# DeltaNet 16×16 block inversion: source rows spread through a DRAM round trip instead of selector matmuls, with the blocks laid out column-major and the aux slots renumbered

A Trainium2 kernel in raw Bass, reviewed for correctness before it was run.

## The reference

~~~python
import jax, jax.numpy as jnp
from jax import lax
import numpy as np
D_MODEL = 2048
BATCH = 1
SEQ = 256
DEPTH = 2
N_MEM = 256
HEAD_DIM = 128
N_MEM_HEADS = 4
MEM_W = N_MEM_HEADS * HEAD_DIM
MIX_W = D_MODEL - MEM_W
DN_HEADS = MIX_W // HEAD_DIM
DN_CHUNK = 64
CONV_W = 5
GM_GROUPS = MIX_W // HEAD_DIM
GM_CHUNK = 128
FFN_HIDDEN = 4 * D_MODEL
N_MIXERS = 2
N_DN_LAYERS = (DEPTH + 1) // 2
N_GM_LAYERS = DEPTH // 2
DN_IN = 4 * MIX_W + 4 * DN_HEADS + MEM_W
GM_IN = 2 * MIX_W + MEM_W
RMS_EPS = 1e-6
L2_EPS = 1e-6
kernel_name = "bidir_hybrid_deltanet_gmlp_memxattn"
def rmsnorm(x, g):
    x32 = x.astype(jnp.float32)
    y = x32 * lax.rsqrt(jnp.mean(jnp.square(x32), axis=-1, keepdims=True) + RMS_EPS)
    return (y * g.astype(jnp.float32)).astype(x.dtype)
def l2norm(x):
    x32 = x.astype(jnp.float32)
    return x32 * lax.rsqrt(jnp.sum(jnp.square(x32), axis=-1, keepdims=True) + L2_EPS)
def centred_depthwise_conv(x, w):
    c = x.shape[-1]
    return lax.conv_general_dilated(
        x, w[:, None, :].astype(x.dtype), window_strides=(1,),
        padding=[(CONV_W // 2, CONV_W // 2)],
        dimension_numbers=("NWC", "WIO", "NWC"), feature_group_count=c)
def chunk_gated_delta(q, k, v, g, beta):
    b_, s_, h_, dk = q.shape
    dv = v.shape[-1]
    n_ch, c = s_ // DN_CHUNK, DN_CHUNK
    def blocks(t):
        return jnp.moveaxis(t.reshape((b_, n_ch, c, h_) + t.shape[3:]), 3, 1)
    q, k, v, g, beta = blocks(q), blocks(k), blocks(v), blocks(g), blocks(beta)
    gc = jnp.cumsum(g, axis=-1)
    incl = jnp.tril(jnp.ones((c, c), dtype=bool))
    strict = jnp.tril(jnp.ones((c, c), dtype=bool), -1)
    diff = gc[..., :, None] - gc[..., None, :]
    decay = jnp.exp(jnp.where(incl, diff, -jnp.inf))
    kb = k * beta[..., None]
    a_low = jnp.where(strict, jnp.einsum("bhnid,bhnjd->bhnij", kb, k) * decay, 0.0)
    lower = a_low + jnp.eye(c, dtype=a_low.dtype)
    rhs = jnp.concatenate([v * beta[..., None], kb * jnp.exp(gc)[..., None]], axis=-1)
    sol = lax.linalg.triangular_solve(lower, rhs, left_side=True, lower=True,
                                      unit_diagonal=True)
    u, w = sol[..., :dv], sol[..., dv:]
    attn = jnp.einsum("bhnid,bhnjd->bhnij", q, k) * decay
    q_dec = q * jnp.exp(gc)[..., None]
    g_last = gc[..., -1:]
    k_dec = k * jnp.exp(g_last - gc)[..., None]
    chunk_decay = jnp.exp(g_last)[..., None]
    xs = tuple(jnp.moveaxis(t, 2, 0) for t in (u, w, q_dec, k_dec, attn, chunk_decay))
    def step(state, inp):
        u_n, w_n, qd_n, kd_n, at_n, cd_n = inp
        v_new = u_n - jnp.einsum("bhck,bhkv->bhcv", w_n, state)
        o = (jnp.einsum("bhck,bhkv->bhcv", qd_n, state)
             + jnp.einsum("bhij,bhjv->bhiv", at_n, v_new))
        state = state * cd_n + jnp.einsum("bhck,bhcv->bhkv", kd_n, v_new)
        return state, o
    state0 = jnp.zeros((b_, h_, dk, dv), jnp.float32)
    _, o = lax.scan(step, state0, xs)
    return jnp.transpose(o, (1, 0, 3, 2, 4)).reshape(b_, s_, h_, dv)
def deltanet_mixer(xn, w_in, conv_w, a_log, dt_bias, out_g):
    b_, s_, _ = xn.shape
    h_ = DN_HEADS
    proj = xn @ w_in
    qkv, z, a, bt, q_mem = jnp.split(
        proj, [3 * MIX_W, 4 * MIX_W, 4 * MIX_W + 2 * h_, 4 * MIX_W + 4 * h_], axis=-1)
    qkv = jax.nn.silu(centred_depthwise_conv(qkv, conv_w))
    q, k, v = jnp.split(qkv, 3, axis=-1)
    q = l2norm(q.reshape(b_, s_, h_, HEAD_DIM)) * (HEAD_DIM ** -0.5)
    k = l2norm(k.reshape(b_, s_, h_, HEAD_DIM))
    v = v.reshape(b_, s_, h_, HEAD_DIM).astype(jnp.float32)
    g = -jnp.exp(a_log.reshape(-1).astype(jnp.float32)) * jax.nn.softplus(
        a.astype(jnp.float32) + dt_bias.reshape(-1).astype(jnp.float32))
    beta = jax.nn.sigmoid(bt.astype(jnp.float32))
    o_f = chunk_gated_delta(q, k, v, g[..., :h_], beta[..., :h_])
    flip = lambda t: jnp.flip(t, axis=1)
    o_b = flip(chunk_gated_delta(flip(q), flip(k), flip(v),
                                 flip(g[..., h_:]), flip(beta[..., h_:])))
    o = rmsnorm(o_f + o_b, out_g) * jax.nn.silu(
        z.reshape(b_, s_, h_, HEAD_DIM).astype(jnp.float32))
    return o.reshape(b_, s_, MIX_W).astype(xn.dtype), q_mem
def spatial_gating_mixer(xn, w_in, v_g, w_s, b_s):
    b_, s_, _ = xn.shape
    proj = xn @ w_in
    u, v, q_mem = jnp.split(proj, [MIX_W, 2 * MIX_W], axis=-1)
    u = jax.nn.gelu(u)
    v = rmsnorm(jax.nn.gelu(v), v_g)
    v = v.reshape(b_, s_ // GM_CHUNK, GM_CHUNK, GM_GROUPS, HEAD_DIM)
    sg = (jnp.einsum("gij,bnjge->bnige", w_s.astype(v.dtype), v)
          + b_s.T[None, None, :, :, None].astype(v.dtype))
    return u * sg.reshape(b_, s_, MIX_W), q_mem
def memory_attention(q_mem, mem_n, w_kv):
    b_, s_, _ = q_mem.shape
    kv = mem_n @ w_kv
    k, v = jnp.split(kv, 2, axis=-1)
    k = k.reshape(b_, -1, N_MEM_HEADS, HEAD_DIM).astype(jnp.float32)
    v = v.reshape(b_, -1, N_MEM_HEADS, HEAD_DIM).astype(jnp.float32)
    q = q_mem.reshape(b_, s_, N_MEM_HEADS, HEAD_DIM).astype(jnp.float32)
    scores = jnp.einsum("bshd,bmhd->bhsm", q, k) * (HEAD_DIM ** -0.5)
    p = jax.nn.softmax(scores, axis=-1)
    o = jnp.einsum("bhsm,bmhd->bshd", p, v)
    return o.reshape(b_, s_, MEM_W).astype(q_mem.dtype)
def setup_inputs(seed: int = 0) -> dict:
    key = jax.random.key(seed)
    ks = jax.random.split(key, 24)
    f32 = jnp.float32
    nrm = lambda k, shape, scale: jax.random.normal(k, shape, f32) * scale
    gain = lambda k, shape: 1.0 + 0.05 * jax.random.normal(k, shape, f32)
    dt = jnp.exp(jax.random.uniform(ks[5], (N_DN_LAYERS, 2, DN_HEADS), f32)
                 * (np.log(0.1) - np.log(0.001)) + np.log(0.001))
    return {
        "x": nrm(ks[0], (BATCH, SEQ, D_MODEL), 1.0),
        "mem": nrm(ks[1], (BATCH, N_MEM, D_MODEL), 1.0),
        "mem_norm_g": gain(ks[2], (D_MODEL,)),
        "tok_norm_g": gain(ks[3], (DEPTH, D_MODEL)),
        "dn_w_in": nrm(ks[4], (N_DN_LAYERS, D_MODEL, DN_IN), D_MODEL ** -0.5),
        "dn_conv_w": nrm(ks[6], (N_DN_LAYERS, CONV_W, 3 * MIX_W), CONV_W ** -0.5),
        "dn_a_log": jnp.log(jax.random.uniform(ks[7], (N_DN_LAYERS, 2, DN_HEADS), f32, 1.0, 16.0)),
        "dn_dt_bias": dt + jnp.log(-jnp.expm1(-dt)),
        "dn_out_norm_g": gain(ks[8], (N_DN_LAYERS, HEAD_DIM)),
        "gm_w_in": nrm(ks[9], (N_GM_LAYERS, D_MODEL, GM_IN), D_MODEL ** -0.5),
        "gm_v_norm_g": gain(ks[10], (N_GM_LAYERS, MIX_W)),
        "gm_w_s": nrm(ks[11], (N_GM_LAYERS, GM_GROUPS, GM_CHUNK, GM_CHUNK), 0.5 * GM_CHUNK ** -0.5),
        "gm_b_s": gain(ks[12], (N_GM_LAYERS, GM_GROUPS, GM_CHUNK)),
        "mem_w_kv": nrm(ks[13], (DEPTH, D_MODEL, 2 * MEM_W), D_MODEL ** -0.5),
        "tok_w_out": nrm(ks[14], (DEPTH, MIX_W + MEM_W, D_MODEL), (MIX_W + MEM_W) ** -0.5),
        "ffn_norm_g": gain(ks[15], (DEPTH, D_MODEL)),
        "ffn_w1": nrm(ks[16], (DEPTH, D_MODEL, FFN_HIDDEN), D_MODEL ** -0.5),
        "ffn_w2": nrm(ks[17], (DEPTH, FFN_HIDDEN, D_MODEL), FFN_HIDDEN ** -0.5),
        "final_norm_g": gain(ks[18], (D_MODEL,)),
    }
def reference(x, mem, mem_norm_g, tok_norm_g, dn_w_in, dn_conv_w, dn_a_log, dn_dt_bias,
              dn_out_norm_g, gm_w_in, gm_v_norm_g, gm_w_s, gm_b_s, mem_w_kv, tok_w_out,
              ffn_norm_g, ffn_w1, ffn_w2, final_norm_g):
    mem_n = rmsnorm(mem, mem_norm_g)
    h = x
    for layer in range(DEPTH):
        j = layer // N_MIXERS
        xn = rmsnorm(h, tok_norm_g[layer])
        if layer % N_MIXERS == 0:
            mix, q_mem = deltanet_mixer(xn, dn_w_in[j], dn_conv_w[j], dn_a_log[j],
                                        dn_dt_bias[j], dn_out_norm_g[j])
        else:
            mix, q_mem = spatial_gating_mixer(xn, gm_w_in[j], gm_v_norm_g[j],
                                              gm_w_s[j], gm_b_s[j])
        mo = memory_attention(q_mem, mem_n, mem_w_kv[layer])
        h = h + jnp.concatenate([mix, mo], axis=-1) @ tok_w_out[layer]
        hn = rmsnorm(h, ffn_norm_g[layer])
        h = h + jnp.square(jax.nn.relu(hn @ ffn_w1[layer])) @ ffn_w2[layer]
    return rmsnorm(h, final_norm_g)
_drawn_inputs = setup_inputs
def setup_inputs(seed=0):
    import zlib
    import numpy as np
    out = dict(_drawn_inputs(seed))
    spreads = {}
    factors = {'mem_norm_g': 8.0, 'gm_v_norm_g': 21.964, 'gm_b_s': 11.13, 'dn_out_norm_g': 3.748}
    for name, (base, spread) in spreads.items():
        noise = np.random.default_rng([zlib.crc32(name.encode()), seed]).standard_normal(out[name].shape)
        drawn = base * np.exp(spread * noise) if base else spread * noise
        out[name] = __import__('jax').numpy.asarray(drawn.astype(out[name].dtype))
    for name, factor in factors.items():
        out[name] = (out[name] * factor).astype(out[name].dtype)
    return out
~~~

## The kernel before

This version passed the check below.

Parts that the change does not touch are left out, as marked.

~~~python
from contextlib import ExitStack
from itertools import chain
import numpy as np
import concourse.bass as bass
from concourse import mybir
F32 = mybir.dt.float32
F32R = mybir.dt.float32r
ACT = mybir.ActivationFunctionType
ALU = mybir.AluOpType
AX = mybir.AxisListType
P = 128
D = 2048
SEQ = 256
HD = 128
NH = 12
MIX = NH * HD
CONV = 5
HID = 8192
NB = 512
KT = D // P
SLABS = 8
STAGE = 22528
SLOTS = 8
EPS = 1e-6
LEVELS = (16, 32, 64)
BLK = 16
HALF = P // 2
BIG = 1e30
C_ID, C_UP, C_LO, C_BIGF, C_BIGB, C_BLOCK, C_ONE, C_LEV = (0, 128, 256, 384, 512, 640, 768, 896)
C_STAT, C_MOVE, C_HEAD = (C_LEV + len(LEVELS) * HALF + n for n in (0, 2, 4))
C_DIAG, C_SIDE = C_HEAD + NH, C_HEAD + NH + BLK
C_ALL = C_SIDE + 2 * BLK
GATE_K = 56
BLOCK_STEPS = 3 + 3 * 7 + 1
G_G, G_GC, G_EGC, G_EKD, G_BETA, G_NEG = 0, 2, 4, 6, 8, 10
G_ROWS = 12
def shape_constants():
    i = np.arange(P)
    upper = i[:, None] <= i[None, :]
    c = np.zeros((P, C_ALL), np.float32)
    c[:, C_ID:C_ID + P] = np.eye(P)
    c[:, C_UP:C_UP + P] = upper
    c[:, C_LO:C_LO + P] = upper.T
    c[:, C_BIGF:C_BIGF + P] = np.where(upper, 0.0, BIG)
    c[:, C_BIGB:C_BIGB + P] = np.where(upper.T, 0.0, BIG)
    c[:, C_BLOCK:C_BLOCK + P] = i[:, None] // BLK == i[None, :] // BLK
# ... lines 47 to 61 left out
R_KV, R_QM, R_DN = 0, 2, 3
R_OUT = (19, 58)
R_FFN = (27, 62)
R_GM = 51
B_QM, B_DN, B_GM = 2, 3, 53
B_DN1 = B_DN + 3
B_Z2 = B_DN1 + 10
LATE = ("z", "e0", "e1", "q", "k", "v")
B_OUT = (17, 60)
B_FFN = (21, 64)
MOVED = (2, 3, 3)
MOVED_BEFORE = (0, 4, 10)
PART_A = (0, 1, 6, 7, 2, 3)
PART_B = (4, 5)
A_SMALL, A_KT, A_GATE, A_ATT0, A_DN = 0, 1, 5, 9, 21
ORDER = (1, 0, 2)
DA, DD, DAV, DF, DG, DH, DB, DI = 0, 4, 6, 8, 12, 16, 18, 25
V_LEVEL, Q_LEVEL = 0, 1
DV = DI + 6 * (V_LEVEL + 1)
DQ = DI + 6 * (Q_LEVEL + 1) + 2
DFT = DI + 6 * len(LEVELS) + 4
DWV = DFT + 4
DST, DO1, DKS, DQS, DWR, DO2 = DWV + 4, DWV + 6, DWV + 8, DWV + 10, DWV + 12, DWV + 14
DN_AUX = DO2 + 2
A_DN2 = A_DN + 2 * DN_AUX
A_KT1 = A_DN2 + DD
DMA0, DMA2 = DF, DB
A_MIX0 = A_DN2 + DMA0 + 4
A_MIX0A = A_DN2 + DMA2 + 6
A_MIX0B = A_DN2 + DN_AUX + 8
A_FN0 = A_MIX0B + 2
A_TN1 = A_FN0 + 8 - 2 * MOVED[0]
A_WS = A_TN1 + 8 - 2 * MOVED[1]
A_SG = A_WS + 3
A_ATT1 = A_SG + 6
A_MIX1 = A_ATT1 + 12
A_FN1 = A_MIX1 + 6
REFILL = ((), (0,), (1,), (2,), (3,), (4,), (5,), (), (), (6, 7))
REFILL_OUT = 6 * ((),) + ((0,), (1,), (), (2,), (3, 4), (5, 6), (7,))
TURN_OUT = 7 * ((),) + ((4,), (5,), (6, 7))
EARLY_OPERANDS = ((2,), (3,), (4,), (5,), (6,), (7,)) + 3 * ((),) + REFILL[1:]
SMALL_STEP, SQUARES_STEP, RESULT_STEP, KEYS_STEP, X_SQUARES_STEP, GATE_SPLIT_STEP = 4, 8, 10, 12, 19, 21
HEAD_STEPS = 8
MIX_REFILL = ((), (0,), (1,), (2,), (3,), (), (), (), (), (4,), (5,))
N_MEM, N_X, N_FFN0, N_TOK1, N_V, N_FFN1, N_FINAL = range(7)
GN_MEM, GN_TOK, GN_FFN, GN_OUT, GN_BS = 0, 16, 48, 80, 81
N_SMALL = 93
# ... lines 109 to 114 left out
def encoder_trunk(nc, x, mem, x_columns, mem_columns, mem_gain_columns, consts, tok_norm_g, dn_w_in, dn_conv_w, dn_a_log, dn_dt_bias,
                  dn_out_norm_g, gm_w_in, gm_v_norm_g, gm_w_s, gm_b_s, mem_w_kv, tok_w_out, ffn_norm_g,
                  ffn_w1, ffn_w2, final_norm_g, out):
    ctx = ExitStack()
    sem_of = {}
    def sem(name):
        if name not in sem_of:
            sem_of[name] = ctx.enter_context(nc.semaphore(name))
        return sem_of[name]
    def sb(stack, name, shape, dt=F32):
        return stack.enter_context(nc.sbuf_tensor(name, shape, dt))
    with ctx:
        cst = sb(ctx, "cst", [P, C_ALL])
        dn = ExitStack()
        over_r1 = ExitStack()
        rounded = sb(over_r1, "rounded", [P, 4352], F32R)
        over_r1.close()
        r1 = sb(dn, "r1", [P, 6192])
        tok = sb(dn, "tok", [P, 3, 2, NB])
        kqT = sb(dn, "kqT", [P, 2, 4, SEQ])
        over_Y = ExitStack()
        g_up = sb(over_Y, "g_up", [GATE_K, 4, 4, P], F32R)
        over_Y.close()
        Y = sb(dn, "Y", [P, 2, 8, P])
        attnT = sb(dn, "attnT", [P, 2, 2, 4, P])
        state_out = sb(dn, "state_out", [P, 2, 2, NB])
        pairY = sb(dn, "pairY", [P, 2, 4, P])
        gall = sb(dn, "gall", [P, 2 * G_ROWS, NH])
        gs = sb(dn, "gs", [P, 2 * G_ROWS, 4])
# ... lines 144 to 203 left out
        banks = [ctx.enter_context(nc.psum_tensor(f"pair{i}", [P, NB], F32)) for i in range(4)]
        aux = [ctx.enter_context(nc.psum_tensor(f"aux{i}", [P, NB], F32)) for i in range(4)]
# ... lines 206 to 214 left out
        xpad = [qk_pad[:, 0], qk_pad[:, 1], v_pad]
        conv = [qk_conv[:, 0], qk_conv[:, 1], projections[:, 2 * NB:4 * NB].rearrange("p (c t) -> p c t", c=4)]
        NT = r1[:, 0:2048].rearrange("p (d m h i) -> p d m h i", d=2, m=2, h=4)
        XL = r1[:, 2048:4096].rearrange("p (d m h i) -> p d m h i", d=2, m=2, h=4)
        XoddT = r1[:, 4096:5120].rearrange("p (d c i) -> p d c i", d=2, c=4)
        XT0 = r1[:, 5120:6144].rearrange("p (m h i) -> p m h i", m=2, h=4)
        Xodd = r1[:, 5120:6144].rearrange("p (d x j) -> p d x j", d=2, x=8)
        Wmat = [XT0, XL[:, 1]]
        S = state_out[:, 0].rearrange("p d (h i) -> p d h i", h=4)
        o = state_out[:, 1]
        blk_rows = r1[:, 5120:6144].rearrange("p (d y) -> p d y", d=2)[:, :, 0:256].rearrange("p d (x c) -> p d x c", x=8)
        blk_pairs = r1[:, 5376:5888].rearrange("p (x c) -> p x c", x=16)
        blk = r1[:, 4352:4608].rearrange("p (x c) -> p x c", x=16)
        blk_term = r1[:, 4608:4864].rearrange("p (x c) -> p x c", x=16)
        chooser = rounded[:, 2048:2048 + (BLK - 2) * P].rearrange("p (k i) -> p k i", i=P)
        blk_hi = rounded[:, 3840:4096]
        blk_lo = rounded[:, 4096:4352]
        NTodd = Y[:, 0].rearrange("p (d x) i -> p d (x i)", d=2).rearrange("p d (x i) -> p d x i", x=8)
        sq = attnT[:].rearrange("p a b h i -> p (a b) h i")
        by_head = lambda t: t.rearrange("p (h i) -> p h i", h=4)
        v_new = [by_head(tok[:, 0, d]) for d in range(2)]
        kdec = [by_head(tok[:, 1, d]) for d in range(2)]
        v_tok = [by_head(tok[:, 2, m]) for m in range(2)]
        mem_cols = r1[:, 0:4096].rearrange("p (k t) -> p k t", k=KT)
        x_cols = h[:].rearrange("p m (k t) -> p (m k) t", k=KT // 2)
        early_rows = [attnT[:].rearrange("p a b h i -> p (a b h i)"), state_out[:].rearrange("p a b n -> p (a b n)")]
        early = dict(q=r1[:, 4096:5120].rearrange("p (m c) -> p m c", m=2),
                     qT=r1[:, 5120:6144].rearrange("p (h t) -> p h t", h=4),
                     prob=r1[:, 0:2048].rearrange("p (m h t) -> p m h t", m=2, h=4),
# ... lines 244 to 299 left out
        def finish(stages):
            for _ in stages:
                pass
        def pause(steps):
            for _ in range(steps):
                yield
        block = ctx.enter_context(nc.Block())
        @block.sync
        def _(sp):
            def load(w, k0, n0, B, s):
                for kt in (2 * s, 2 * s + 1):
# ... lines 311 to 314 left out
                    if not (isinstance(B, int) and 16 * B + kt < SLOTS):
                        sp.wait_ge(tile_used, B * 16 + (kt + 1 - SLOTS))
                    sp.dma_start(raw[:, kt % SLOTS], rows[:, bass.ds(n0, NB)]).then_inc(landed[kt % SLOTS], 16)
            def stream(w, n0, B, count):
                if count == 1:
# ... lines 320 to 325 left out
            def stream_ffn(layer):
                for half in range(2):
# ... lines 328 to 331 left out
                    def down(i):
                        for s in range(2 * SLABS):
                            B = i * 2 + (half * 16 + B_FFN[layer] + 8 + s // 8)
# ... lines 335 to 352 left out
            def load_small():
                for rows, k in ((tok_norm_g.rearrange("l (k p) -> (l k) p", p=P), GN_TOK),
                                (ffn_norm_g.rearrange("l (k p) -> (l k) p", p=P), GN_FFN),
                                (dn_out_norm_g, GN_OUT), (gm_b_s[0], GN_BS)):
                    n = rows.shape[0]
                    sp.dma_start(small_rows[k - KT:k - KT + n, :], rows).then_inc(sem("rows_loaded"), 16)
                sp.dma_start(conv_rows, dn_conv_w[0].rearrange("t (c p) -> (t c) p", p=P)
                             .rearrange("(a r) p -> r a p", a=2)).then_inc(sem("rows_loaded"), 16)
# ... lines 361 to 364 left out
            for s in range(SLABS):
                load_mem_pair(s)
                load(mem_w_kv[0], 0, 0, 0, s)
                if s == 3:
                    sp.dma_start(cst[:, 0:P], consts[:, 0:P]).then_inc(sem("identity_loaded"), 16)
                    load_small()
                if s in (6, 7):
# ... lines 372 to 380 left out
            sp.dma_start(wg, dn_w_in[0][:, 4 * MIX:4 * MIX + 48].rearrange("(k p) n -> p k n", p=P)
                         ).then_inc(sem("gate_weights_loaded"), 16)
            sp.dma_start(cst[:, P:], consts[:, P:]).then_inc(sem("consts_loaded"), 16)
            for s in range(SLABS):
                load(dn_w_in[0], 0, 4 * MIX + 48, B_QM, s)
# ... lines 386 to 430 left out
            sp.dma_start(ws[:], gm_w_s[0].rearrange("g i j -> i g j")).then_inc(sem("ws_loaded"), 16)
            sp.dma_start(vgain[:], gm_v_norm_g[0:1].broadcast_to([P, MIX])).then_inc(sem("vgain_loaded"), 16)
            stream(gm_w_in[0], MIX + NB, B_GM + 1, 2)
            stream(gm_w_in[0], 2 * MIX, B_GM + 3, 1)
# ... lines 435 to 447 left out
        def _(pe):
            def slab(B, s, R, parity, kt0, act_hi, act_lo, first, last):
                for k in range(2):
# ... lines 451 to 454 left out
                    for m in range(2):
# ... lines 456 to 461 left out
                        mm = pe.matmul(acc, act_lo[:, kt, tokens], w_hi[:, slot], start=False,
                                       stop=last and k == 1)
                    mm.then_inc(tile_used, 1)
            def transposes(n, pieces, rounds=0):
                may_fill(pe, n, rounds)
# ... lines 467 to 523 left out
            def gates():
# ... lines 525 to 527 left out
                for kt in range(KT):
                    mm = pe.matmul(aux[n % 4][0:96, :], wg_both[:, kt], xT[:, kt], start=kt == 0, stop=kt == KT - 1)
                mm.then_inc(aux_filled[n % 4], 1)
                yield
                drained(pe, n)
# ... lines 533 to 541 left out
                for m in range(2):
# ... lines 543 to 546 left out
                    mm = pe.matmul(b[:, 48 + m * 24:72 + m * 24], ones, gall[:, row:row + 2, :], start=True, stop=True)
                mm.then_inc(aux_filled[n % 4], 1)
                yield
                yield
# ... lines 551 to 553 left out
            def attention(layer, n0, R):
# ... lines 555 to 560 left out
                for m in range(2):
                    for hp in range(2):
# ... lines 563 to 565 left out
                        for k in range(2):
                            mm = pe.matmul(aux[n % 4][:, k * 256:(k + 1) * 256], qT[:, 2 * hp + k, m * P:(m + 1) * P],
                                           memKT[:, layer, 2 * hp + k, :], start=True, stop=True)
                        mm.then_inc(aux_filled[n % 4], 1)
                    yield
                yield
# ... lines 572 to 576 left out
                for hp in range(2):
# ... lines 578 to 581 left out
                    for k in range(2):
                        for mt in range(2):
                            mm = pe.matmul(aux[n % 4][:, k * 256:(k + 1) * 256],
                                           memV[:, layer, mt, (2 * hp + k) * P:(2 * hp + k + 1) * P],
                                           probT[:, mt, 2 * hp + k, :], start=mt == 0, stop=mt == 1)
                    mm.then_inc(aux_filled[n % 4], 1)
                yield
            def to_columns(g, X, n):
# ... lines 590 to 610 left out
            def deltanet(g, roomy=False):
# ... lines 612 to 614 left out
                have = lambda n: drained(pe, at(n))
                done = lambda mm, n: mm.then_inc(aux_filled[at(n) % 4], 1)
                def mix_pairs(*pairs):
                    if not roomy:
                        pe.wait_ge(sem("mixed"), 2 * (pairs[0] // 2) + 2)
                        for p in pairs:
                            pair_transposes(mix_fill[0][p], mix, p)
                def product(n, lhs, rhs, width, mats, part=slice(0, P)):
                    fill(n)
                    for i in range(mats):
# ... lines 625 to 645 left out
                        done(mm, n)
                yield
                yield
                yield
                yield
                for m in range(2):
                    have(DG + 2 * m)
                    have(DG + 2 * m + 1)
                    transposes(at(DH + m), [(k * P, NT[:, 1, m, k, :]) for k in range(4)])
                yield
                mix_pairs(2, 3)
                yield
                def spread_rows(*slots):
                    for j in slots:
                        fill(DB + j)
                        if j == 0:
                            pe.wait_ge(sem("block_parts"), g * 2 + 2)
                            pe.wait_ge(sem("rows_chosen"), g + 1)
                        for i in range(2):
                            row = BLK - 2 - 2 * j - i
                            for part in (blk_hi, blk_lo):
                                mm = pe.matmul(bank(DB + j)[:, i * 256:(i + 1) * 256], chooser[:, row - 1], part,
                                               start=part is blk_hi, stop=part is blk_lo)
                        done(mm, DB + j)
                spread_rows(0, 1, 2, 3)
                yield
                yield
                yield
                spread_rows(4, 5, 6)
                yield
                yield
                yield
                yield
                two_of = lambda t, d, c: t[:, d, 2 * c:2 * c + 2, :].rearrange("p x j -> p (x j)")
                for l, s in enumerate(LEVELS):
                    even = lambda c, d: XL[:, d, c // 2, 2 * (c % 2):2 * (c % 2) + 2, :].rearrange(
                        "p h (b two s) -> p h b two s", two=2, s=s)[:, :, :, 0, :]
                    for d in range(2):
                        pe.wait_ge(sem("odd_rows_ready"), g * 2 * len(LEVELS) + (2 * l + d + 1))
                        if l == 0:
                            pe.wait_ge(sem("blocks_placed"), g * 2 + (d + 1))
                        else:
                            have(level_aux(l - 1, d, "XY"))
                        product(level_aux(l, d, "Y"), lambda c: two_of(NTodd, d, c), lambda c: even(c, d), P, 4)
                    for d in range(2):
# ... lines 691 to 750 left out
            def late_stream(g):
                for c in range(5):
                    B = g * 5 + (B_DN1 + c)
# ... lines 754 to 764 left out
            for g in range(2):
                beside(chain(deltanet(g, True), heads_ahead(g + 1)), late_stream(g))
            def projection_part(part, t, R):
                for n in range(4):
                    for j, p in enumerate(part):
# ... lines 770 to 784 left out
            def ffn(layer, next_steps, next_refill=None):
                for half in range(2):
# ... lines 787 to 797 left out
                    def last_down(early=3):
# ... lines 799 to 801 left out
                        B = half * 16 + B_FFN[layer] + 15
                        for m in range(2):
                            tokens = slice(m * P, (m + 1) * P)
                            acc = banks[2 * ((R_FFN[layer] + 11) % 2) + m][:]
                            for kt in range(KT - 2 * early, KT):
# ... lines 807 to 812 left out
                                if m == 1:
                                    mm.then_inc(tile_used, 1)
                                elif kt == KT - 1:
                                    mm.then_inc(sem("first_tokens_done"), 1)
                    def down(i, c):
                        for s in range(16):
# ... lines 819 to 834 left out
            def mixing():
# ... lines 836 to 842 left out
                for m in range(2):
                    pe.wait_ge(sem("v_normalised"), m + 1)
                    for q in range(3):
                        n = A_SG + 3 * m + q
                        may_fill(pe, n)
                        for k in range(4):
                            i = 4 * q + k
                            mm = pe.matmul(aux[n % 4][:, k * P:(k + 1) * P], wsT[:, i, :], vg[:, m, i * P:(i + 1) * P],
                                           start=True, stop=True)
                        mm.then_inc(aux_filled[n % 4], 1)
                    yield
                yield
# ... lines 855 to 880 left out
        def _(act):
# ... lines 882 to 908 left out
            def operand_hi(n, p, gain):
                filled(act, n)
                if gain is None:
                    act.activation(xT_hi[:, 2 * p:2 * p + 2, :], pair(n), ACT.Copy).then_inc(sem("xT_hi_ready"), 2)
                elif gain == GN_OUT:
                    act.activation(xT_hi[:, 2 * p:2 * p + 2, :], pair(n), ACT.Copy, scale=gains[:, gain:gain + 1]
# ... lines 915 to 966 left out
            def early_steps():
                for step in range(3 * SLABS):
# ... lines 969 to 975 left out
                    if step == SMALL_STEP + 1:
                        n = A_SMALL
                        filled(act, n)
                        act.activation(gains[:, KT:], aux[n % 4][:, 0:N_SMALL - KT], ACT.Copy).then_inc(sem("other_gains"), 1)
                        freed(act.activation(conv_w[:], aux[n % 4][:, P:P + 180], ACT.Copy), n)
                        act.wait_ge(sem("other_gains"), 1)
# ... lines 982 to 991 left out
                    if step == GATE_SPLIT_STEP:
                        act.wait_ge(sem("gate_weights_loaded"), 16)
                        act.activation(wg_hi[:], wg, ACT.Copy).then_inc(sem("gate_hi"), 1)
                    yield
            beside(early_steps(), chain(block_steps(0), block_steps(1, memory_result(1)),
# ... lines 997 to 1043 left out
            def centre_taps(g, X, first):
                if X == 2:
                    filled(act, group_slot(g, first + 1))
                for hp in range(2):
                    n = group_slot(g, first + hp)
                    filled(act, n)
                    for k in range(2):
                        w = conv_w[:, bass.ds(g * 4 + (CONV // 2 * 36 + X * 12 + 2 * hp + k), 1)]
                        act.activation(conv[X][:, 2 * hp + k], pair(n)[:, k], ACT.Copy, scale=w).then_inc(sem("centre_tap"), 1)
                    freed(act.activation(xpad[X][:, 2 * hp:2 * hp + 2, 2:2 + SEQ], pair(n), ACT.Copy), n)
            def silu(g, X):
# ... lines 1055 to 1082 left out
            def deltanet(g, roomy=False):
# ... lines 1084 to 1092 left out
                def attention_part():
                    if not roomy:
                        slab_done(act, 8 * B_Z2 + 7)
                        act.activation(xT_hi[:, 12:16, :], moT[0], ACT.Copy).then_inc(sem("xT_hi_ready"), 4)
                silu(g, 0)
                centre_taps(g, 2, DAV)
                yield
                mix_pairs(0, 1)
                yield
                for f in range(4):
                    drained(act, at(DF + f))
                    act.activation(NT[:, f // 2, f % 2], NT[:, f // 2, f % 2], ACT.Exp).then_inc(sem("decay_ready"), 1)
                yield
                act.wait_ge(sem("silu_done"), g * 3 + 2)
                act.activation(chooser.rearrange("p k (b i) -> p k b i", i=BLK),
                               ident.rearrange("p (b k) -> p k b", k=BLK)[:, 1:BLK - 1].unsqueeze(3)
                               .broadcast_to([P, BLK - 2, P // BLK, BLK]), ACT.Copy).then_inc(sem("rows_chosen"), 1)
                yield
                yield
                yield
                for m in range(2):
                    drained(act, at(DG + 2 * m))
                    drained(act, at(DG + 2 * m + 1))
                for q in range(4):
                    part = slice(32 * q, 32 * q + 32)
                    act.activation(blk_rows[part], NT[part, :, :, :, part].rearrange("p d m h i -> p d (m h) i"),
                                   ACT.Copy).then_inc(sem("block_rows"), 1)
                yield
                def odd_rows(s):
                    for d in range(2):
                        act.activation(NTodd[:, d].rearrange("p x (b s) -> p x b s", s=s),
                                       NT[:, d].rearrange("p m h (b two s) -> p (m h) b two s", two=2, s=s)[:, :, :, 1, :],
                                       ACT.Copy).then_inc(sem("odd_rows_ready"), 1)
                for m in range(2):
                    n = DH + m
# ... lines 1128 to 1139 left out
                for l, s in enumerate(LEVELS):
                    for d in range(2):
# ... lines 1142 to 1145 left out
                        act.activation(Xodd[:, d].rearrange("p x (b s) -> p x b s", s=s),
                                       XL[:, d].rearrange("p m h (b two s) -> p (m h) b two s", two=2, s=s)[:, :, :, 1, :],
                                       ACT.Copy).then_inc(sem("odd_columns_ready"), 1)
                    for d in range(2):
                        n = level_aux(l, d, "XT")
# ... lines 1151 to 1221 left out
            def up_tail(layer, half, B, last=None, before=None):
                for s in range(2, SLABS):
# ... lines 1224 to 1231 left out
                    if s == 5 and before is not None:
# ... lines 1233 to 1235 left out
                        for m in range(2):
                            act.activation(tiles[:, m], hidden_T[:, j, m], ACT.Copy).then_inc(sem("hidden_hi"), 1)
                    if s == 3 and last is not None:
                        it, j = last
# ... lines 1240 to 1243 left out
            def ffn(layer, stages=None, next_steps=None):
                for half in range(2):
# ... lines 1246 to 1254 left out
                    B = half * 16 + B_FFN[layer] + 8
# ... lines 1256 to 1305 left out
            def out_split():
# ... lines 1307 to 1310 left out
                slab_done(act, 8 * (B_GM + 6) + 7)
                act.activation(xT_hi[:, 12:16, :], moT[1], ACT.Copy).then_inc(sem("xT_hi_ready"), 4)
                for pairs in MIX_REFILL[8:]:
                    for p in pairs:
# ... lines 1315 to 1336 left out
        def _(dve):
# ... lines 1338 to 1451 left out
            def gates():
# ... lines 1453 to 1473 left out
                dve.wait_ge(sem("gate_rows_loaded"), 32)
                dve.tensor_tensor(gtmp[:, 0], gt[:, :, 0:24], over(rows24[:, 1], 2), ALU.add).then_inc(steps, 1)
                dve.wait_ge(steps, 1)
                dve.tensor_scalar(gtmp[:, 1], gtmp[:, 0], -1.0, None, ALU.mult).then_inc(steps, 1)
# ... lines 1478 to 1482 left out
                dve.wait_ge(sem("gate_exps"), 4)
                dve.tensor_tensor(gtmp[:, 0], gtmp[:, 0], gtmp[:, 4], ALU.add).then_inc(steps, 1)
                dve.wait_ge(steps, 5)
                dve.tensor_tensor(gtmp[:, 0], gtmp[:, 0], over(rows24[:, 0], 2), ALU.mult).then_inc(steps, 1)
                dve.wait_ge(steps, 6)
                gm = lambda a: gall[:, 2 * a:2 * a + 4, :].rearrange("p (m d) h -> p m (d h)", m=2)
                dve.tensor_scalar(gm(G_G), gtmp[:, 0], -1.0, None, ALU.mult).then_inc(steps, 1)
                dve.tensor_scalar(gtmp[:, 3], gtmp[:, 3], 1.0, None, ALU.add).then_inc(steps, 1)
                dve.wait_ge(steps, 8)
                dve.reciprocal(gm(G_BETA), gtmp[:, 3]).then_inc(steps, 1)
# ... lines 1493 to 1508 left out
                dve.wait_ge(parts, 2)
                dve.tensor_tensor(gate_parts[:, :, NH:24], sums, gate_parts[:, :, 0:NH].bitcast(F32), ALU.subtract).then_inc(parts, 1)
                dve.wait_ge(parts, 3)
                dve.tensor_copy(gate_parts[:, :, 32:GATE_K], gate_parts[:, :, 0:24].bitcast(F32)).then_inc(parts, 1)
# ... lines 1513 to 1517 left out
                scalars = lambda c: (cst[0:GATE_K, c:c + 1], cst[0:GATE_K, c + 1:c + 2])
                dve.tensor_scalar(gate_stat[:], rows_of, *scalars(C_STAT), ALU.mult, ALU.add).then_inc(sem("gate_stat"), 1)
                dve.wait_ge(sem("gate_stat"), 1)
                freed(dve.tensor_scalar(gate_move, rows_of, *scalars(C_MOVE), ALU.mult, ALU.add), n)
# ... lines 1522 to 1547 left out
            def convolve(g, X, *steps):
                taps = sem("conv_tap")
                for i in steps:
# ... lines 1551 to 1554 left out
                    for c in range(4):
# ... lines 1556 to 1558 left out
                        dve.scalar_tensor_tensor(out=conv[X][:, c], in0=xpad[X][:, c, tap:tap + SEQ], scalar=w,
                                                 in1=conv[X][:, c], op0=ALU.mult, op1=ALU.add).then_inc(taps, 1)
            def heads_ahead(g):
                dve.wait_ge(sem("padded"), g * 2 + 2)
# ... lines 1563 to 1566 left out
            def deltanet(g, roomy=False):
# ... lines 1568 to 1583 left out
                def means():
                    dve.wait_ge(sem("head_squares1"), g * 8 + 8)
                    dve.tensor_scalar(ss[:, 1], ss[:, 1], 1.0, EPS, ALU.mult, ALU.add).then_inc(sem("head_means"), 1)
                    dve.wait_ge(sem("head_means"), g + 1)
                    dve.reciprocal(rs[:, 0], ss[:, 1]).then_inc(sem("head_inverse"), 1)
# ... lines 1589 to 1645 left out
                        free(e, n)
                    yield
                values_taps(1)
                yield
                made = sem("block_step")
                base_made = g * (BLOCK_STEPS)
                dve.wait_ge(sem("block_rows"), g * 4 + 4)
                dve.transpose(blk_pairs[:, 0:8], blk_rows[:, 0]).then_inc(made, 1)
                dve.wait_ge(made, base_made + 1)
                dve.tensor_tensor(blk_pairs, blk_pairs, cst[:, C_SIDE:C_SIDE + 2 * BLK].unsqueeze(1).broadcast_to([P, 16, 2 * BLK]),
                                  ALU.mult).then_inc(made, 1)
                dve.wait_ge(made, base_made + 2)
                dve.tensor_tensor(blk, blk_pairs[:, :, 0:BLK], blk_pairs[:, :, BLK:], ALU.add).then_inc(made, 1)
                dve.wait_ge(made, base_made + 3)
                dve.tensor_copy(blk_hi, blk.rearrange("p x c -> p (x c)")).then_inc(sem("block_parts"), 1)
                dve.wait_ge(sem("block_parts"), g * 2 + 1)
                dve.tensor_tensor(blk_lo, blk.rearrange("p x c -> p (x c)"), blk_hi.bitcast(F32), ALU.subtract
                                  ).then_inc(sem("block_parts"), 1)
                yield
                values_taps(2)
                yield
                attention_part()
                mix_pairs(2, 3)
                yield
                def eliminate(*slots):
                    for j in slots:
                        fil(DB + j)
                        for i in range(2):
                            row = BLK - 2 - 2 * j - i
                            dve.wait_ge(made, base_made + 3 + 3 * j + 2 * i)
                            e = dve.tensor_tensor(blk_term[:, :, 0:row], bank(DB + j)[:, i * 256:(i + 1) * 256]
                                                  .rearrange("p (x c) -> p x c", c=BLK)[:, :, 0:row],
                                                  blk[:, :, row:row + 1].broadcast_to([P, 16, row]), ALU.mult)
                            if i == 0:
                                e.then_inc(made, 1)
                                dve.wait_ge(made, base_made + 3 + 3 * j + 1)
                            else:
                                free(e, DB + j)
                                have(DB + j)
                            dve.tensor_tensor(blk[:, :, 0:row], blk[:, :, 0:row], blk_term[:, :, 0:row], ALU.add
                                              ).then_inc(made, 1)
                values_taps(3)
                yield
                eliminate(0, 1)
                yield
                eliminate(2, 3)
                yield
                yield
                eliminate(4, 5, 6)
                yield
                dve.wait_ge(made, base_made + 3 + 21)
                dve.tensor_tensor(blk, blk, cst[:, C_DIAG:C_DIAG + BLK].unsqueeze(1).broadcast_to([P, 16, BLK]), ALU.add
                                  ).then_inc(made, 1)
                dve.wait_ge(made, base_made + BLOCK_STEPS)
                for d in range(2):
                    dve.tensor_tensor(XL[:, d].rearrange("p m h (b c) -> p (m h) b c", c=BLK),
                                      blk[:, 8 * d:8 * d + 8].unsqueeze(2).broadcast_to([P, 8, P // BLK, BLK]),
                                      cst[:, C_BLOCK:C_BLOCK + P].rearrange("p (b c) -> p b c", c=BLK).unsqueeze(1)
                                      .broadcast_to([P, 8, P // BLK, BLK]), ALU.mult).then_inc(sem("blocks_placed"), 1)
                yield
                yield
                for l, s in enumerate(LEVELS):
                    mask = cst[:, C_LEV + l * HALF:C_LEV + (l + 1) * HALF]
                    for d in range(2):
                        n = level_aux(l, d, "Y")
                        fil(n)
                        for side in range(2):
                            part = slice(side * HALF, (side + 1) * HALF)
                            e = dve.tensor_tensor(pairY[part, d, :, part], heads(n)[part, :, part],
# ... lines 1715 to 1771 left out
                for m in range(2):
                    om = by_head(o[:, m])
                    dve.tensor_tensor(om, om, rows(rs[:, 2, m], P), ALU.mult).then_inc(sem("out_normed"), 1)
                for m in range(2):
                    dve.wait_ge(result_drained[m], g * 6 + (R_DN + 6))
# ... lines 1777 to 1785 left out
            def heads_stream():
                for t in range(8 * B_DN, 8 * B_DN1):
                    split((t + 2) // 8, (t + 2) % 8)
                    X = t // 8 - B_DN
# ... lines 1790 to 1815 left out
            for g in range(2):
                beside(chain(deltanet(g, True), heads_ahead(g + 1)), late_stream(g))
            def out_part(part, t, R):
                for n in range(4):
                    for j in range(len(part)):
# ... lines 1821 to 1867 left out
            def final_scale(m):
                dve.wait_ge(sem("eps_added"), 1)
                dve.wait_ge(sem("block_squares"), 7 + m)
                dve.tensor_reduce(stat[:, 0, m:m + 1], parts[:, m], AX.X, ALU.add).then_inc(sem("final_sums"), 1)
                dve.wait_ge(sem("gained"), 7 + m)
                dve.wait_ge(sem("final_rstd"), m + 1)
# ... lines 1874 to 1876 left out
            def ffn(layer, stages=None, next_steps=None):
                for half in range(2):
# ... lines 1879 to 1887 left out
                    def down(i, between=None):
                        B = half * 16 + B_FFN[layer] + 8 + 2 * i
# ... lines 1890 to 1904 left out
                B = B_FFN[layer] + 30
# ... lines 1906 to 1983 left out
        def _(pool):
            def inverse_root(dst, src, width, mult, eps, name, first):
                pool.tensor_scalar(dst, src, mult, eps, ALU.mult, ALU.add).then_inc(sem(name), 1)
                pool.wait_ge(sem(name), first + 1)
                pool.tensor_tensor(dst, dst, neg_half[:, 0:width], ALU.pow).then_inc(sem(name), 1)
# ... lines 1989 to 2014 left out
                                       ).then_inc(sem("gates_spread"), 1)
            def deltanet(g, roomy=False):
                at = lambda n: group_slot(g, n)
                have = lambda n: drained(pool, at(n))
                flat = lambda t: t.rearrange("p m h -> p (m h)")
                pool.tensor_copy(gs[:], gall[:, :, bass.ds(g * 4, 4)]).then_inc(sem("group_gates"), 1)
                have(DAV + 1)
                z = zeros[:, 0:2].unsqueeze(1).broadcast_to([P, 4, 2])
                for c in (0, 2 + SEQ):
                    pool.tensor_tensor(v_pad[:, :, c:c + 2], z, z, ALU.add).then_inc(sem("v_padded"), 1)
                pool.wait_ge(sem("head_means"), g + 1)
                pool.tensor_tensor(flat(rs[:, 1]), flat(ss[:, 1]), pos_half[:], ALU.pow).then_inc(sem("head_root"), 1)
                if g < 2:
                    for d in range(2):
                        have(level_aux(len(LEVELS) - 1, d, "Y"))
                    spread_gates(g + 1)
                pool.wait_ge(sem("out_means"), g + 1)
                pool.tensor_tensor(flat(rs[:, 2]), flat(ss[:, 2]), neg_half[:], ALU.pow).then_inc(sem("out_rstd"), 1)
                if g < 2:
                    pad_heads()
                pool.wait_ge(sem("mixed"), g * 2 + 2)
            def pad_heads():
                for c in (0, 2 + SEQ):
                    pool.memset(qk_pad[:, :, :, c:c + 2], 0.0).then_inc(sem("padded"), 1)
            pad_heads()
# ... lines 2040 to 2076 left out
_INS = ["x", "mem", "tok_norm_g", "dn_w_in", "dn_conv_w", "dn_a_log", "dn_dt_bias", "dn_out_norm_g",
        "gm_w_in", "gm_v_norm_g", "gm_w_s", "gm_b_s", "mem_w_kv", "tok_w_out", "ffn_norm_g", "ffn_w1", "ffn_w2",
        "final_norm_g"]
def kernel(**inputs):
# ... lines 2081 to 2084 left out
    for name in _INS:
        a = np.ascontiguousarray(inputs[name])
        arrays[f"in_{name}"] = a
        args[name] = nc.dram_tensor(f"in_{name}", a.shape, mybir.dt.from_np(a.dtype), kind="ExternalInput").ap()
    by_columns = lambda t: np.ascontiguousarray(t[0].T.reshape(KT, P, SEQ).transpose(1, 0, 2))
    for name in ("x", "mem"):
        arrays[f"in_{name}_columns"] = by_columns(arrays[f"in_{name}"])
        args[f"{name}_columns"] = nc.dram_tensor(f"in_{name}_columns", (P, KT, SEQ), F32, kind="ExternalInput").ap()
    arrays["in_mem_gain_columns"] = np.ascontiguousarray(np.asarray(inputs["mem_norm_g"]).reshape(KT, P).T)
    args["mem_gain_columns"] = nc.dram_tensor("in_mem_gain_columns", (P, KT), F32, kind="ExternalInput").ap()
    arrays["in_consts"] = shape_constants()
    args["consts"] = nc.dram_tensor("in_consts", (P, C_ALL), F32, kind="ExternalInput").ap()
    out = nc.dram_tensor("out_0", (1, SEQ, D), F32, kind="ExternalOutput").ap()
# ... lines 2098 to 2101 left out
~~~

## The change

Each 16×16 diagonal block is inverted by substitution, and every partition of a block needs copies of the block's rows 1 to 14. The earlier version made those copies with selector matmuls on a two-part rounded split, which cost seven PSUM slots, a selector table and a pair of split operations per group. The new version has GpSimd write the blocks to a DRAM scratch tensor and read each row back, broadcast to its 16 partitions. VectorE then eliminates directly from SBUF in full fp32, with the 16 matrices innermost, and TensorE only pauses for those steps.

~~~diff
--- before.py
+++ after.py
@@ -30,9 +30,10 @@
 C_STAT, C_MOVE, C_HEAD = (C_LEV + len(LEVELS) * HALF + n for n in (0, 2, 4))
 C_DIAG, C_SIDE = C_HEAD + NH, C_HEAD + NH + BLK
 C_ALL = C_SIDE + 2 * BLK
 GATE_K = 56
-BLOCK_STEPS = 3 + 3 * 7 + 1
+BLOCK_STEPS = 3 + 4 * 7 + 1
+ROWS_FAR = 7
 G_G, G_GC, G_EGC, G_EKD, G_BETA, G_NEG = 0, 2, 4, 6, 8, 10
 G_ROWS = 12
 def shape_constants():
     i = np.arange(P)
@@ -74,9 +75,9 @@
 PART_A = (0, 1, 6, 7, 2, 3)
 PART_B = (4, 5)
 A_SMALL, A_KT, A_GATE, A_ATT0, A_DN = 0, 1, 5, 9, 21
 ORDER = (1, 0, 2)
-DA, DD, DAV, DF, DG, DH, DB, DI = 0, 4, 6, 8, 12, 16, 18, 25
+DA, DD, DAV, DF, DG, DH, DI = 0, 4, 6, 8, 12, 16, 18
 V_LEVEL, Q_LEVEL = 0, 1
 DV = DI + 6 * (V_LEVEL + 1)
 DQ = DI + 6 * (Q_LEVEL + 1) + 2
 DFT = DI + 6 * len(LEVELS) + 4
@@ -84,9 +85,9 @@
 DST, DO1, DKS, DQS, DWR, DO2 = DWV + 4, DWV + 6, DWV + 8, DWV + 10, DWV + 12, DWV + 14
 DN_AUX = DO2 + 2
 A_DN2 = A_DN + 2 * DN_AUX
 A_KT1 = A_DN2 + DD
-DMA0, DMA2 = DF, DB
+DMA0, DMA2 = DF, DI
 A_MIX0 = A_DN2 + DMA0 + 4
 A_MIX0A = A_DN2 + DMA2 + 6
 A_MIX0B = A_DN2 + DN_AUX + 8
 A_FN0 = A_MIX0B + 2
@@ -125,11 +126,8 @@
         return stack.enter_context(nc.sbuf_tensor(name, shape, dt))
     with ctx:
         cst = sb(ctx, "cst", [P, C_ALL])
         dn = ExitStack()
-        over_r1 = ExitStack()
-        rounded = sb(over_r1, "rounded", [P, 4352], F32R)
-        over_r1.close()
         r1 = sb(dn, "r1", [P, 6192])
         tok = sb(dn, "tok", [P, 3, 2, NB])
         kqT = sb(dn, "kqT", [P, 2, 4, SEQ])
         over_Y = ExitStack()
@@ -223,13 +221,13 @@
         S = state_out[:, 0].rearrange("p d (h i) -> p d h i", h=4)
         o = state_out[:, 1]
         blk_rows = r1[:, 5120:6144].rearrange("p (d y) -> p d y", d=2)[:, :, 0:256].rearrange("p d (x c) -> p d x c", x=8)
         blk_pairs = r1[:, 5376:5888].rearrange("p (x c) -> p x c", x=16)
-        blk = r1[:, 4352:4608].rearrange("p (x c) -> p x c", x=16)
-        blk_term = r1[:, 4608:4864].rearrange("p (x c) -> p x c", x=16)
-        chooser = rounded[:, 2048:2048 + (BLK - 2) * P].rearrange("p (k i) -> p k i", i=P)
-        blk_hi = rounded[:, 3840:4096]
-        blk_lo = rounded[:, 4096:4352]
+        blk = r1[:, 4672:4928].rearrange("p (c x) -> p c x", c=BLK)
+        blk_term = r1[:, 5120:5376].rearrange("p (c x) -> p c x", c=BLK)
+        far_rows = r1[:, 2048:4096].rearrange("p (k c x) -> p k c x", k=8, c=BLK)
+        near_rows = r1[:, 4096:4672].rearrange("p (k c x) -> p k c x", k=6, c=6)
+        blocks_out = nc.dram_tensor("blocks_out", (P, 256), F32, kind="Internal").ap()
         NTodd = Y[:, 0].rearrange("p (d x) i -> p d (x i)", d=2).rearrange("p d (x i) -> p d x i", x=8)
         sq = attnT[:].rearrange("p a b h i -> p (a b) h i")
         by_head = lambda t: t.rearrange("p (h i) -> p h i", h=4)
         v_new = [by_head(tok[:, 0, d]) for d in range(2)]
@@ -654,29 +652,9 @@
                     transposes(at(DH + m), [(k * P, NT[:, 1, m, k, :]) for k in range(4)])
                 yield
                 mix_pairs(2, 3)
                 yield
-                def spread_rows(*slots):
-                    for j in slots:
-                        fill(DB + j)
-                        if j == 0:
-                            pe.wait_ge(sem("block_parts"), g * 2 + 2)
-                            pe.wait_ge(sem("rows_chosen"), g + 1)
-                        for i in range(2):
-                            row = BLK - 2 - 2 * j - i
-                            for part in (blk_hi, blk_lo):
-                                mm = pe.matmul(bank(DB + j)[:, i * 256:(i + 1) * 256], chooser[:, row - 1], part,
-                                               start=part is blk_hi, stop=part is blk_lo)
-                        done(mm, DB + j)
-                spread_rows(0, 1, 2, 3)
-                yield
-                yield
-                yield
-                spread_rows(4, 5, 6)
-                yield
-                yield
-                yield
-                yield
+                yield from pause(7)
                 two_of = lambda t, d, c: t[:, d, 2 * c:2 * c + 2, :].rearrange("p x j -> p (x j)")
                 for l, s in enumerate(LEVELS):
                     even = lambda c, d: XL[:, d, c // 2, 2 * (c % 2):2 * (c % 2) + 2, :].rearrange(
                         "p h (b two s) -> p h b two s", two=2, s=s)[:, :, :, 0, :]
@@ -1103,11 +1081,8 @@
                     drained(act, at(DF + f))
                     act.activation(NT[:, f // 2, f % 2], NT[:, f // 2, f % 2], ACT.Exp).then_inc(sem("decay_ready"), 1)
                 yield
                 act.wait_ge(sem("silu_done"), g * 3 + 2)
-                act.activation(chooser.rearrange("p k (b i) -> p k b i", i=BLK),
-                               ident.rearrange("p (b k) -> p k b", k=BLK)[:, 1:BLK - 1].unsqueeze(3)
-                               .broadcast_to([P, BLK - 2, P // BLK, BLK]), ACT.Copy).then_inc(sem("rows_chosen"), 1)
                 yield
                 yield
                 yield
                 for m in range(2):
@@ -1654,53 +1629,44 @@
                 dve.wait_ge(made, base_made + 1)
                 dve.tensor_tensor(blk_pairs, blk_pairs, cst[:, C_SIDE:C_SIDE + 2 * BLK].unsqueeze(1).broadcast_to([P, 16, 2 * BLK]),
                                   ALU.mult).then_inc(made, 1)
                 dve.wait_ge(made, base_made + 2)
-                dve.tensor_tensor(blk, blk_pairs[:, :, 0:BLK], blk_pairs[:, :, BLK:], ALU.add).then_inc(made, 1)
-                dve.wait_ge(made, base_made + 3)
-                dve.tensor_copy(blk_hi, blk.rearrange("p x c -> p (x c)")).then_inc(sem("block_parts"), 1)
-                dve.wait_ge(sem("block_parts"), g * 2 + 1)
-                dve.tensor_tensor(blk_lo, blk.rearrange("p x c -> p (x c)"), blk_hi.bitcast(F32), ALU.subtract
-                                  ).then_inc(sem("block_parts"), 1)
+                dve.tensor_tensor(blk.rearrange("p c x -> p x c"), blk_pairs[:, :, 0:BLK], blk_pairs[:, :, BLK:], ALU.add
+                                  ).then_inc(made, 1)
                 yield
                 values_taps(2)
                 yield
                 attention_part()
                 mix_pairs(2, 3)
                 yield
-                def eliminate(*slots):
-                    for j in slots:
-                        fil(DB + j)
-                        for i in range(2):
-                            row = BLK - 2 - 2 * j - i
-                            dve.wait_ge(made, base_made + 3 + 3 * j + 2 * i)
-                            e = dve.tensor_tensor(blk_term[:, :, 0:row], bank(DB + j)[:, i * 256:(i + 1) * 256]
-                                                  .rearrange("p (x c) -> p x c", c=BLK)[:, :, 0:row],
-                                                  blk[:, :, row:row + 1].broadcast_to([P, 16, row]), ALU.mult)
-                            if i == 0:
-                                e.then_inc(made, 1)
-                                dve.wait_ge(made, base_made + 3 + 3 * j + 1)
-                            else:
-                                free(e, DB + j)
-                                have(DB + j)
-                            dve.tensor_tensor(blk[:, :, 0:row], blk[:, :, 0:row], blk_term[:, :, 0:row], ALU.add
-                                              ).then_inc(made, 1)
+                def eliminate(*rows):
+                    for row in rows:
+                        n = base_made + 3 + 2 * (BLK - 2 - row)
+                        spread = far_rows[:, row - ROWS_FAR, 0:row] if row >= ROWS_FAR else near_rows[:, row - 1, 0:row]
+                        dve.wait_ge(made, n)
+                        dve.tensor_tensor(blk_term[:, 0:row], spread, blk[:, row:row + 1].broadcast_to([P, row, 16]), ALU.mult
+                                          ).then_inc(made, 1)
+                        dve.wait_ge(made, n + 1)
+                        dve.tensor_tensor(blk[:, 0:row], blk[:, 0:row], blk_term[:, 0:row], ALU.add).then_inc(made, 1)
                 values_taps(3)
                 yield
-                eliminate(0, 1)
-                yield
-                eliminate(2, 3)
-                yield
-                yield
-                eliminate(4, 5, 6)
-                yield
-                dve.wait_ge(made, base_made + 3 + 21)
-                dve.tensor_tensor(blk, blk, cst[:, C_DIAG:C_DIAG + BLK].unsqueeze(1).broadcast_to([P, 16, BLK]), ALU.add
+                dve.wait_ge(sem("far_rows_spread"), 128 * (g + 1))
+                eliminate(14, 13, 12, 11)
+                yield
+                eliminate(10, 9, 8, 7)
+                yield
+                yield
+                dve.wait_ge(sem("near_rows_spread"), 128 * (g + 1))
+                eliminate(6, 5, 4, 3, 2, 1)
+                yield
+                dve.wait_ge(made, base_made + 3 + 28)
+                dve.tensor_tensor(blk, blk, cst[:, C_DIAG:C_DIAG + BLK].unsqueeze(2).broadcast_to([P, BLK, 16]), ALU.add
                                   ).then_inc(made, 1)
                 dve.wait_ge(made, base_made + BLOCK_STEPS)
                 for d in range(2):
                     dve.tensor_tensor(XL[:, d].rearrange("p m h (b c) -> p (m h) b c", c=BLK),
-                                      blk[:, 8 * d:8 * d + 8].unsqueeze(2).broadcast_to([P, 8, P // BLK, BLK]),
+                                      blk[:, :, 8 * d:8 * d + 8].rearrange("p c x -> p x c").unsqueeze(2)
+                                      .broadcast_to([P, 8, P // BLK, BLK]),
                                       cst[:, C_BLOCK:C_BLOCK + P].rearrange("p (b c) -> p b c", c=BLK).unsqueeze(1)
                                       .broadcast_to([P, 8, P // BLK, BLK]), ALU.mult).then_inc(sem("blocks_placed"), 1)
                 yield
                 yield
@@ -2023,8 +1989,18 @@
                 for c in (0, 2 + SEQ):
                     pool.tensor_tensor(v_pad[:, :, c:c + 2], z, z, ALU.add).then_inc(sem("v_padded"), 1)
                 pool.wait_ge(sem("head_means"), g + 1)
                 pool.tensor_tensor(flat(rs[:, 1]), flat(ss[:, 1]), pos_half[:], ALU.pow).then_inc(sem("head_root"), 1)
+                pool.wait_ge(sem("block_step"), g * BLOCK_STEPS + 3)
+                pool.dma_start(blocks_out, blk.rearrange("p c x -> p (c x)")).then_inc(sem("blocks_out"), 16)
+                pool.wait_ge(sem("blocks_out"), 16 * (g + 1))
+                rows_of = blocks_out.rearrange("(b k) y -> b k y", k=BLK)
+                for b in range(P // BLK):
+                    pool.dma_start(far_rows[BLK * b:BLK * b + BLK].rearrange("p k c x -> p k (c x)"),
+                                   rows_of[b:b + 1, ROWS_FAR:BLK - 1].broadcast_to([BLK, 8, 256])).then_inc(sem("far_rows_spread"), 16)
+                for b in range(P // BLK):
+                    pool.dma_start(near_rows[BLK * b:BLK * b + BLK].rearrange("p k c x -> p k (c x)"),
+                                   rows_of[b:b + 1, 1:ROWS_FAR, 0:96].broadcast_to([BLK, 6, 96])).then_inc(sem("near_rows_spread"), 16)
                 if g < 2:
                     for d in range(2):
                         have(level_aux(len(LEVELS) - 1, d, "Y"))
                     spread_gates(g + 1)
~~~

## The check

The check is the build for the chip, then a run in the instruction-level simulator with its race detector on. The run must end, and the outputs must be finite and agree with the reference within bounds. The ways it can end:

A. it passes
B. a data race: two accesses to the same memory (SBUF, PSUM or DRAM) that nothing orders, a PSUM bank conflict among them
C. a semaphore race: a wait that different increments can meet, or an increment or clear that is not ordered with a wait and can change what the wait sees
D. deadlock or hang: instructions wait on each other for ever, whether the build finds the cycle, the simulator stops, or the run times out
E. NaN or inf turns up in an output or on the way
F. wrong values: finite, but they differ from the reference by more than the check allows
G. a read of memory that was never written or still holds another tile's data, or an access out of bounds
H. the build refuses the kernel: no space, an operand or instruction that the hardware rules do not allow, or a check of the builder such as low-precision accumulation
I. the chip stops the program with an error

## The review, before the run

**Scratch layout in `r1`.** `far_rows` takes 2048:4096 (8·256) and `near_rows` takes 4096:4672 (6·6·16 = 576). `blk` is 4672:4928 and `blk_term` is 5120:5376. These four are disjoint.
- `blk_term` reuses the `blk_rows[:, 0]` columns. Their only reader, the transpose, finished at block step 1, and `blk_pairs` starts at 5376.
- `Xodd` and `XL` reuse these columns only after the elimination. The `XL` placement waits for `base_made + BLOCK_STEPS`. `Xodd` is copied from `XL`, so it should follow `blocks_placed`; that wait is in lines not shown.
- `blk` now lies in the d=1 half of `XoddT`, which cannot be refilled before `XL[:, 1]` is placed.

**DMA writes over old `XL` and `XoddT`.** Pool issues them after `block_step >= g*BLOCK_STEPS + 3`. VectorE reaches that step after ACT's `block_rows` of this group and after PE slots of this group. The previous group's PE and ACT reads are therefore behind it. For g=0 the same chain covers the early attention and memory views.

**DMA read of `blk` against elimination.** The read ends before `pool.wait_ge(sem("blocks_out"), 16 * (g + 1))`. The far DMAs follow, and VectorE writes `blk` again only after `far_rows_spread`. Safe.

**`blocks_out` in DRAM.** It is fully written (128×256) before any read, and the read waits for the completion semaphore. The next group's write waits for its block step 3. VectorE reaches that only after both spread waits of the group before.

**Counts.**
- Eight DMAs of 16 give 128 per group on each spread semaphore. The waits are 128, 256 and 384, and no partial sum can meet them.
- `made` counts 3 + 14·2 + 1 = 32 = `BLOCK_STEPS`. Row 14 starts at base+3 and row 1 at base+29, ending at base+31, which matches the wait `base_made + 3 + 28`.

**Indices.**
- `rows_of[b, 7:15]` fills eight far rows, read at `row - ROWS_FAR`. `rows_of[b, 1:7, 0:96]` fills six near rows, read at `row - 1` with at most six columns, all written.
- DRAM row 16b+k is position k of block b, as the selector chose before.
- The rows come from the blocks before elimination, as before. The order is still 14 down to 1.
- `C_DIAG` moves to `unsqueeze(2)`, and the placement transposes back with `p c x -> p x c`. That operand has three free dimensions.

**Aux slots.** `DB` goes away and `DI` becomes 18. `DMA2` therefore keeps the value 18, and the inserted mix slots stay between `DH` and the levels. `DN_AUX` falls from 67 to 60. The old odd size already shifted banks between groups, so nothing relied on alignment. Fill of slot `DI` now depends on slot 14, or on `DH` in the last group. Both are drained without any level work.

**Step alignment.** PE had 3 + 4 yields after the one that follows `mix_pairs(2, 3)`, and `pause(7)` keeps that. The visible ACT and VectorE yields are unchanged.

**Lost ordering.** PE no longer waits for `block_parts` or `rows_chosen`. Its next work still waits for `odd_rows_ready` and `blocks_placed`, which come later than both.

**Least trusted place.** It is the position of the Pool DMA block. Pool first passes `have(DAV + 1)` and `head_means`, and VectorE now blocks on Pool inside elimination. If `means()` ran after elimination, the two engines would wait on each other. The call is not shown, but the reciprocal it makes looks like the key normalisation that scales NT. NT must be complete before `block_rows`, so `means()` should come earlier. The values' slot is also drained earlier in ACT's order.

Pool's later waits (the last-level Y slot, `out_means`) come after the inserted code.

**Numerics and build.** Copies are now exact fp32 rather than a hi plus lo sum. The DMAs do not cast and only the source repeats. Each is small: at most 128 runs. Net semaphores rise by one. Unseen uses of `DB` or `rounded` would fail the build, but the old size 4352 equals the end of `blk_lo`, so `rounded` appears to have served only this code.

Chances: A 0.86, B 0.04, C 0.01, D 0.04, E 0.01, F 0.01, G 0.01, H 0.02, I 0.00.

Forecast: A

## The result

The version passed the check. It also gave the right result on a Trainium2 chip.

## Which parts matter

Each of these was run through the same check:

- the change without its part at lines 1702 to 2027 (from `blk[:, 8 * d:8 * d + 8].unsqueeze(2).broadcast_to([P, 8, P // BLK, BLK`) of the kernel before: deadlocked ("DeadlockException: Deadlock detected! / simulate(): machine quiescent with 42 timeline(s) still parked — deadlock: /   core 0 I-15210: parked on SemWait { wait: SyncWait { sync_type: semaphore, id: 102, ant_name: Some("raw_landed2"), wait_mode: sem_ge_imm, wait_value: Some(272), wait_reg: None }, receive_overhead_ns: 8 }")

## Why

**What the part left out shows.** The left-out span reaches from the `XL` placement operand to the GpSimd block that writes and reads back `blocks_out`. It therefore holds every increment of `far_rows_spread` and `near_rows_spread`.

In code order, VectorE's `dve.wait_ge(sem("far_rows_spread"), 128 * (g + 1))` stands before `eliminate(14, 13, 12, 11)`. Its counterpart is Pool's eight `dma_start` calls after `head_root`. Without them VectorE should never pass this wait in the first group. The engines that need `blocks_placed` then stall as well.

The message names only a wait for 272 on `raw_landed2`. At 16 per load this is the seventeenth load of that slot. A block of 16 tiles uses slot 2 at `kt` 2 and 10, so by `16 * B + kt` it is block 8. `B_DN1` is 6, so this is `c = 2` of `g = 0` in `late_stream`. That count takes `raw_landed2` to be `landed[2]`. The place fits a stall in the first group, but the parked VectorE wait itself is not printed.

**Place of the block in Pool's order.** Pool issues the DMAs before `have(level_aux(len(LEVELS) - 1, d, "Y"))`. VectorE drains that slot only after elimination. Moved below that line, for a group where it runs, Pool would wait for VectorE while VectorE waited for Pool (not run). The earlier wait on `head_means` is another possible cycle. The passing run shows that its increment comes in time.

**DRAM round trip.** `pool.wait_ge(sem("blocks_out"), 16 * (g + 1))` separates the store from the sixteen loads. The Trainium skill's page "DMA: Bandwidth & Descriptors" says that neither queue nor engine orders a DMA behind an earlier one whose bytes it reads. Without the wait, the loads could fetch unwritten or previous-group bytes (not run). The same wait ends the read of `blk` before VectorE changes it.

**Counts.** Eight loads of 16 give exactly 128 per group on each spread semaphore. `made` takes 3 steps, two for each of 14 rows, and one for the diagonal: 32, the value of `BLOCK_STEPS`. Row 1 ends at base + 31, which `base_made + 3 + 28` asks for. The old constant of 25 would have shifted every later base (not run).

**Memory.** `far_rows`, `near_rows`, `blk` and `blk_term` occupy 2048:4096, 4096:4672, 4672:4928 and 5120:5376 of `r1`. `blk_term` overlies `blk_rows[:, 0]`, whose transpose completes at block step 1.

**Layout.** The blocks are now column by matrix. The write through `blk.rearrange("p c x -> p x c")`, the diagonal's `unsqueeze(2)` and the placement's `blk[:, :, 8 * d:8 * d + 8].rearrange("p c x -> p x c")` agree. The old placement slice `blk[:, 8 * d:8 * d + 8]` has the same shape, so it would build and mix columns with matrices. The left-out run stalled too early to show this.

**Not settled.** The single left-out run removed the placement and the DMAs together, so it does not test them apart. No run moved the block, dropped the wait on `blocks_out` by itself or altered a count by itself.

## On a chip

The result states that this version also gave the right result on a Trainium2 chip, so the pass was borne out there. The wait on `blocks_out` is what keeps each group's reads of `blocks_out` behind its write, by the DMA page already named. Nothing shown tells how many chip runs were made or at what speed.

## The review in hindsight

The forecast of A was right. The deciding step was to follow Pool's program order: "Pool's later waits (the last-level Y slot, `out_means`) come after the inserted code", together with the count "Eight DMAs of 16 give 128 per group on each spread semaphore."

The doubt it named, that VectorE now blocks on Pool inside elimination, was the right one. It closed the `means()` question by inference, since "The call is not shown", and kept 0.04 for a deadlock. The finished run confirms that `head_means` arrives in time. The run with the last part left out deadlocks, which fits the dependence of VectorE on Pool that the review singled out.

Its counts of 32 block steps, of `DN_AUX` falling from 67 to 60 and of seven pauses agree with the code. No real flaw appears.

## What to carry to other kernels

When a copy moves from one engine to another, place the new producer in its engine's program order and check that no wait before it depends on work behind the consumer's new wait. Count the increments per trip against each wait, and update any step constant that later trips use as a base. Before issuing a DMA that reads back what an earlier DMA wrote, wait on the first one's completion semaphore: the same queue or engine does not order them, as the Trainium skill's DMA page states.
